# A change to a kernel

A Trainium2 kernel in raw Bass. Each change is traced through the code before it is run; then its result is given, and at the end why.

## The inputs

From the reference program:

~~~python
D_MODEL = 1024
BATCH = 1
SEQ = 256
DEPTH = 4
CTX_LEN = 256
GRID_W = 64
N_MIXERS = 3
EPS = 1e-6
NA_HEADS = 16
NA_HEAD_DIM = D_MODEL // NA_HEADS
NA_KH = 8
NA_KW = 16
NA_SCALE = NA_HEAD_DIM ** -0.5
RET_HEADS = 4
RET_QK_DIM = D_MODEL // RET_HEADS
RET_V_DIM = 2 * D_MODEL // RET_HEADS
RET_CHUNK = 128
ROPE_BASE = 10000.0
CONV_WIDTH = 31
FFN_HIDDEN = 2816
FFN_CONV_WIDTH = 3
N_NA_LAYERS = (DEPTH + 2) // 3
N_RET_LAYERS = (DEPTH + 1) // 3
N_CONV_LAYERS = DEPTH // 3
kernel_name = 'hybrid_na_retnet_conformer_dit'
F32 = jnp.float32
_drawn_inputs = setup_inputs
def setup_inputs(seed: int = 0) -> dict:
    key = jax.random.key(seed)
    ks = iter(jax.random.split(key, 48))
    D = D_MODEL
    def nrm(shape, scale):
        return jax.random.normal(next(ks), shape, F32) * scale
    base_logit = jnp.log(jnp.power(2.0, 5.0 + jnp.arange(RET_HEADS, dtype=F32)) - 1.0)
    return {
        'x': nrm((BATCH, SEQ, D), 1.0),
        'c': nrm((BATCH, D), 1.0),
        'ctx': nrm((BATCH, CTX_LEN, D), 1.0),
        'c_ctx': nrm((D,), 1.0),
        'ada_w': nrm((DEPTH, D, 6 * D), D ** -0.5),
        'ada_b': nrm((DEPTH, 6 * D), 0.02),
        'norm_mix': 1.0 + nrm((DEPTH, D), 0.1),
        'norm_ffn': 1.0 + nrm((DEPTH, D), 0.1),
        'na_w_qkv': nrm((N_NA_LAYERS, D, 3 * D), D ** -0.5),
        'na_w_o': nrm((N_NA_LAYERS, D, D), D ** -0.5),
        'na_q_gain': 1.0 + nrm((N_NA_LAYERS, NA_HEAD_DIM), 0.1),
        'na_k_gain': 1.0 + nrm((N_NA_LAYERS, NA_HEAD_DIM), 0.1),
        'na_rpb': nrm((N_NA_LAYERS, NA_HEADS, 2 * NA_KH - 1, 2 * NA_KW - 1), 0.1),
        'ret_w_q': nrm((N_RET_LAYERS, D, RET_HEADS * RET_QK_DIM), D ** -0.5),
        'ret_w_k': nrm((N_RET_LAYERS, D, RET_HEADS * RET_QK_DIM), D ** -0.5),
        'ret_w_v': nrm((N_RET_LAYERS, D, RET_HEADS * RET_V_DIM), D ** -0.5),
        'ret_w_g': nrm((N_RET_LAYERS, D, RET_HEADS * RET_V_DIM), D ** -0.5),
        'ret_w_o': nrm((N_RET_LAYERS, RET_HEADS * RET_V_DIM, D), (RET_HEADS * RET_V_DIM) ** -0.5),
        'ret_gn_gain': 1.0 + nrm((N_RET_LAYERS, RET_HEADS * RET_V_DIM), 0.1),
        'ret_decay_logit': base_logit + nrm((N_RET_LAYERS, 2, RET_HEADS), 0.1),
        'cv_w_pw1': nrm((N_CONV_LAYERS, D, 2 * D), D ** -0.5),
        'cv_b_pw1': nrm((N_CONV_LAYERS, 2 * D), 0.02),
        'cv_w_dw': nrm((N_CONV_LAYERS, CONV_WIDTH, D), CONV_WIDTH ** -0.5),
        'cv_b_dw': nrm((N_CONV_LAYERS, D), 0.02),
        'cv_ln_g': 1.0 + nrm((N_CONV_LAYERS, D), 0.1),
        'cv_ln_b': nrm((N_CONV_LAYERS, D), 0.02),
        'cv_w_pw2': nrm((N_CONV_LAYERS, D, D), D ** -0.5),
        'cv_b_pw2': nrm((N_CONV_LAYERS, D), 0.02),
        'ffn_w_up': nrm((DEPTH, D, 2 * FFN_HIDDEN), D ** -0.5),
        'ffn_w_dw': nrm((DEPTH, FFN_CONV_WIDTH, FFN_HIDDEN), FFN_CONV_WIDTH ** -0.5),
        'ffn_b_dw': nrm((DEPTH, FFN_HIDDEN), 0.02),
        'ffn_w_down': nrm((DEPTH, FFN_HIDDEN, D), FFN_HIDDEN ** -0.5),
    }
def setup_inputs(seed=0):
    import zlib
    import numpy as np
    out = dict(_drawn_inputs(seed))
    spreads = {}
    factors = {'na_q_gain': 4.091,
     'na_k_gain': 4.361,
     'na_rpb': 8.0,
     'cv_b_pw1': 8.0,
     'cv_b_dw': 8.0,
     'cv_ln_b': 8.0,
     'cv_b_pw2': 6.909,
     'ffn_b_dw': 3.375}
    for name, (base, spread) in spreads.items():
        noise = np.random.default_rng([zlib.crc32(name.encode()), seed]).standard_normal(out[name].shape)
        drawn = base * np.exp(spread * noise) if base else spread * noise
        out[name] = __import__('jax').numpy.asarray(drawn.astype(out[name].dtype))
    for name, factor in factors.items():
        out[name] = (out[name] * factor).astype(out[name].dtype)
    return out
~~~

## The kernel

This version passes the check below. Parts that the changes do not touch are left out, as marked.

~~~python
from contextlib import ExitStack
import numpy as np
import concourse.bass as bass
from concourse import mybir
F32 = mybir.dt.float32
F32R = mybir.dt.float32r
ALU = mybir.AluOpType
ACT = mybir.ActivationFunctionType
AX = mybir.AxisListType.X
P = 128
D = 1024
C = D // P
CTX = 256
SEQ = 256
T = CTX + SEQ
TB = T // P
# ... lines 17 to 101 left out
def bodies(engine, count, unroll=False):
    if unroll:
        yield from range(count)
    else:
        with engine.Fori(0, count) as i:
            yield i
def peeled(engine, count):
    yield 0, True
    if count > 1:
        with engine.Fori(1, count) as i:
            yield i, False
def build(nc, x, ada, weights, ada_in, ada_bias, gain, na_gain, rpb, na_mask, rope, decay, dist, gn_gain,
# ... lines 114 to 116 left out
    with ctx:
        def sb(name, shape, dt=F32):
            return ctx.enter_context(nc.sbuf_tensor(name, shape, dt))
        def sem(name):
            return ctx.enter_context(nc.semaphore(name))
        X = sb("X", [P, C, T])
        Hhi = sb("Hhi", [P, C, T], F32R)
        with nc.sbuf_tensor("O", [P, C, TB, P], F32) as O:
# ... lines 125 to 130 left out
        hb = sb("hb", [P, 2, T])
        total = sb("total", [P, T])
        square = sb("square", [P, 2, T])
        root = sb("root", [P, T])
        last_square = root
        diagonal = root
        token_root = sb("token_root", [P, 2 * TB])
# ... lines 138 to 150 left out
        one = sb("one", [P, P])
# ... lines 152 to 159 left out
        stats = sb("stats", [P, TB, 6])
        mv = sb("mv", [P, TB, 2])
        sd4 = sb("sd4", [P, TB])
# ... lines 163 to 165 left out
        MIXER = 2 * C * T + TB * D + NA_HEADS * 6 * GRID_W + 6 * T
        RETENTION = 2 * C * T + 4 * TB * D + 2 * DIST_W
        cv = hb
# ... lines 169 to 174 left out
        _, cos_sin = region(("cos_skip", [P, 2 * C * T + 2 * TB * D], F32), ("cos_sin", [P, 2, SEQ], F32))
        QK, V, rel, prob, probT, Qz = region(
            ("QK", [P, 2 * C, T], F32), ("V", [P, TB, D], F32), ("rel", [P, NA_HEADS, 6, GRID_W], F32),
            ("prob", [P, 2, T], F32), ("probT", [P, 2, T], F32), ("Qz", [P, 2, T], F32))
        _, rel_in = region(("na_qk", [P, 2 * C * T], F32), ("rel_in", [P, NA_HEADS // 2 * 6, GRID_W], F32))
        _, na_sq, na_root = region(("na_skip", [P, 2 * C * T + TB * D + NA_HEADS * 6 * GRID_W], F32),
                                   ("na_sq", [P, 2, T], F32), ("na_root", [P, 4, T], F32))
        QKr, Vr, On, decay_t = region(
            ("QKr", [P, 2 * C, T], F32), ("Vr", [P, TB, 2 * D], F32), ("On", [P, TB, 2 * D], F32),
# ... lines 184 to 186 left out
        _, rope_t = region(("ret_skip", [P, 2 * C * T + 2 * TB * 2 * D], F32), ("rope_t", [P, 4, SEQ], F32))
        A = [[hb[:, 0, :], square[:, 0, :], square[:, 1, :]], [hb[:, 1, :], root[:, :], total[:, :]]]
        ring = [hb[:, 0, :], hb[:, 1, :], square[:, 0, :], square[:, 1, :]]
        U, Uhi, Ulo, odd, Wc, glu_s, Dhi, Dlo, w_hi, w_lo, one_d = region(
            ("U", [P, 2, 2, CTX + 2 * CONV_PAD], F32), ("Uhi", [P, 2, 2, CTX + 2 * CONV_PAD], F32R),
            ("Ulo", [P, 2, 2, CTX + 2 * CONV_PAD], F32R), ("odd", [P, 2, T], F32), ("Wc", [P, C, T], F32),
            ("glu_s", [P, 2, T], F32), ("Dhi", [P, 2, PE_TAPS, P], F32R), ("Dlo", [P, 2, PE_TAPS, P], F32R),
            ("w_hi", [P, C, PE_TAPS], F32R), ("w_lo", [P, C, PE_TAPS], F32R), ("one_d", [P, P], F32))
        bank = [ctx.enter_context(nc.psum_tensor(f"bank{b}", [P, 512], F32)) for b in range(8)]
# ... lines 196 to 230 left out
        h_hi = sem("h_hi")
# ... lines 232 to 243 left out
        exped = sem("exped")
        p_turned = sem("p_turned")
        p_copied = sem("p_copied")
        attended = sem("attended")
        inverted = sem("inverted")
        o_stored = sem("o_stored")
        o_turned = sem("o_turned")
        rope_step = sem("rope_step")
        dist_loaded = sem("dist_loaded")
        decayed = sem("decayed")
        mask_made = sem("mask_made")
        ret_scored = sem("ret_scored")
        weighted = sem("weighted")
        ret_out = sem("ret_out")
        gn_stat = sem("gn_stat")
        gn_root = sem("gn_root")
        gn_rstd = sem("gn_rstd")
        gn_done = sem("gn_done")
        gn_turned = sem("gn_turned")
        ot_copied = sem("ot_copied")
        gate_silu = sem("gate_silu")
        y_made = sem("y_made")
        y_hi = sem("y_hi")
        glu_sigmoid = sem("glu_sigmoid")
        pads_cleared = sem("pads_cleared")
        filter_split = sem("filter_split")
        diag_made = sem("diag_made")
        u_hi = sem("u_hi")
        u_lo = sem("u_lo")
        tap_done = sem("tap_done")
# ... lines 274 to 279 stand in the diff
        ln_diagonal = sem("ln_diagonal")
        ln_spread = sem("ln_spread")
        ln_centred = sem("ln_centred")
        ln_square = sem("ln_square")
        ln_scaled = sem("ln_scaled")
        ln_silu = sem("ln_silu")
        cv_y = sem("cv_y")
        ffn_tap = sem("ffn_tap")
        gelu_done = sem("gelu_done")
# ... lines 289 to 294 stand in the diff
        pe_first = mid - PE_TAPS // 2
        pe_taps = list(range(pe_first, pe_first + PE_TAPS))
        taps = [k for k in range(CONV_W) if k not in pe_taps]
        def sum_steps(r):
            return 1 + 2 * (C - 1) + 2 * (HALVED[r] == 2)
        def sum_first(r):
            return sum(sum_steps(q) for q in range(r))
        def ctx_first(r):
            return sum(HALVED[:r])
        def upto(r, tok):
            return 2 * r + 1 if tok == CT or r == 2 * DEPTH - 1 else 2 * r + 2
        def norm_tokens(layer, part):
            return XT if layer == DEPTH - 1 and part == 1 else ALL
        def residual_end(r):
            p = layers[r // 2]
            return p["up_tile"] if r % 2 else p["mix_tile"]
        def token_blocks(tok):
            return (2, 3) if tok == XT else (0, 1) if tok == CT else (0, 1, 2, 3)
        def spread_bank(r, tok):
            return bank[7 if HALVED[r] and tok == XT else 5]
        def streams(tok):
            return 2 if tok == ALL else 1
        def shared(n):
            return n < IN_V + IN_HEADS or any(p["hosts"] and p["cond_up"] <= n < p["cond_down"] for p in layers)
        def shared_before(n):
            return sum(shared(q) for q in range(n))
        def weighed(n):
            return 2 * (n + 1) - shared_before(n + 1)
        def in_down(layer, group):
            p = layers[layer]
            return [p["cond_down"] + q for q, g in enumerate(IN_DOWN[layer > 0]) if g == group] if p["hosts"] else []
        def in_out(m):
            return [IN_V + IN_HEADS + q for q, at in enumerate(IN_O) if at == m]
        def halves(tok):
            return ((1, XT),) if tok == XT else ((0, CT), (1, XT))
        FIRST_CONSTS = [(ada_bias, bias_ada), (ones, one), (identity, ident)]
# ... lines 331 to 336 left out
        def _(sp):
# ... lines 338 to 350 left out
            for layer, p in enumerate(layers):
# ... lines 352 to 359 left out
        def _(pool):
            g = nc.gpsimd
            def clear_total(r, tok):
                if r:
                    pool.wait_ge(norm_summed, upto(r - 1, XT))
                g.memset(total[:, tok], 0.0).then_inc(sum_step, 1)
            def add_square(r, nth, c, tok):
                g.tensor_tensor(square[:, c % 2, tok], X[:, c, tok], X[:, c, tok], ALU.mult).then_inc(sum_step, 1)
                pool.wait_ge(sum_step, sum_first(r) + 2 + 2 * nth)
                g.tensor_tensor(total[:, tok], total[:, tok], square[:, c % 2, tok], ALU.add).then_inc(sum_step, 1)
# ... lines 370 to 384 left out
            def pairs_staged(layer):
# ... lines 386 to 390 left out
                for half in range(2):
# ... lines 392 to 402 left out
                    g.tensor_tensor(rel[:, some * half:some * (half + 1), :, :].rearrange("p h a k -> p (h a) k"),
                                    rel_in[:, :, ::-1],
                                    mask[:, None, :].to_broadcast([P, some * 6, GRID_W]), ALU.add)\
# ... lines 406 to 428 left out
            g.memset(eps[:, :], EPS).then_inc(c_ready, 1)
            pool.wait_ge(x_loaded, 16)
            clear_total(0, ALL)
            for c in range(C - 1):
                add_square(0, c, c, ALL)
            for layer, p in enumerate(layers):
                r = 2 * layer
                if layer % 3 == 0:
                    pairs_staged(layer)
                    out_tile = p["mix_tile"] + 24
                elif layer % 3 == 1:
                    def add(dst, a0, b0):
                        return g.tensor_tensor(dst, decay_t[:, 0, a0:a0 + CTX], decay_t[:, 1, b0:b0 + CTX], ALU.add)
                    for h in range(RET_HEADS):
                        if h:
                            pool.wait_ge(mask_made, 6 * h)
                        else:
                            pool.wait_ge(rope_step, 17)
                        g.dma_start(decay_t[:, :, :], dist).then_inc(dist_loaded, 16)
                        pool.wait_ge(decayed, 2 * h + 2)
                        for b, (left, right) in enumerate((((P, 3 * P), (3 * P, P)), ((0, 2 * P), (2 * P, 0)),
                                                           ((P, 3 * P), (0, 2 * P)))):
                            if h >= 2:
                                pool.wait_ge(ret_out, 3 * (h - 2) + b + 1)
                            add(A[h % 2][b][:, CT], *left).then_inc(mask_made, 1)
                            add(A[h % 2][b][:, XT], *right).then_inc(mask_made, 1)
                    pool.wait_ge(ret_out, 3 * RET_HEADS)
                    out_tile = p["mix_tile"] + 48
                else:
                    pool.wait_ge(norm_summed, upto(r, XT))
# ... lines 459 to 464 stand in the diff
                    with pool.Fori(0, FC // 2) as i:
                        for q in range(PER_LAP):
                            scale_weights(p["cond_up"] + q, PER_LAP, i)
                if layer < DEPTH - 1:
                    after_residual(r + 2, p["down_tile"], ALL)
        @block.tensor
        def _(pe):
            t = nc.tensor
            def three(dst, st, w, hi, lo, start, stop):
                t.matmul(dst, Whi[:, st.slot, w], hi, start=start, stop=False)
                t.matmul(dst, Whi[:, st.slot, w], lo, start=False, stop=False)
                return t.matmul(dst, Wlo[:, st.slot, w], hi, start=False, stop=stop)
            def three_moving(dst, st, w, hi, lo, start, stop):
                t.matmul(dst, hi, Whi[:, st.slot, w], start=start, stop=False)
                t.matmul(dst, lo, Whi[:, st.slot, w], start=False, stop=False)
                return t.matmul(dst, hi, Wlo[:, st.slot, w], start=False, stop=stop)
            def tile(index, static, groups, hi, lo, tok, ready=None):
                pe.wait_ge(tile_free, index + 1)
                dst, k, count = bank[static % 4], 0, sum(n for _, n in groups)
                for st, n in groups:
                    pe.wait_ge(lo_split, st.n + 1)
                    for q in range(n):
                        if ready:
                            pe.wait_ge(ready[0], ready[1] + k + 1)
                        last = three(dst[:, tok], st, slice(P * q, P * q + P), hi[:, k, tok], lo[:, k, tok],
                                     k == 0, k == count - 1)
                        k += 1
                    last.then_inc(weights_used, 1)
            def two_tiles(index, steps, tok, ready):
                pe.wait_ge(tile_free, index + 2)
                pe.wait_ge(lo_split, steps[1].n + 1)
                for k in range(C):
                    pe.wait_ge(h_ready, ready + k + 1)
                    for m in range(2):
                        last = three(bank[m][:, tok], steps[m], slice(P * k, P * k + P), Hhi[:, k, tok],
# ... lines 500 to 502 left out
            def three_tiles(index, steps, ready, r):
                def third(tok):
                    for k in range(C):
                        last = three(bank[2][:, tok], steps[2], slice(P * k, P * k + P), Hhi[:, k, tok],
# ... lines 507 to 510 left out
                for k in range(C):
                    pe.wait_ge(h_ready, ready + k + 1)
                    for m in range(2):
                        three(bank[m][:, CT], steps[m], slice(P * k, P * k + P), Hhi[:, k, CT], Hlo[:, k, CT],
# ... lines 515 to 522 left out
                for k in range(C):
                    pe.wait_ge(h_ready, ready + C + k + 1)
                    for m in range(2):
                        last = three(bank[m][:, XT], steps[m], slice(P * k, P * k + P), Hhi[:, k, XT],
# ... lines 527 to 530 left out
            def last_halves(index, tiles, groups, hi, lo, r):
                for m in tiles:
                    pe.wait_ge(tile_free, index + m + 1)
                    k, count = 0, sum(n for _, n in groups[m])
                    for st, n in groups[m]:
                        pe.wait_ge(lo_split, st.n + 1)
                        for q in range(n):
                            last = three(bank[m][:, CT], st, slice(P * q, P * q + P), hi[:, k, CT], lo[:, k, CT],
                                         k == 0, k == count - 1)
                            k += 1
                    last.then_inc(ctx_made, 1)
                done = 0
                for m in tiles:
                    k = 0
                    for st, n in groups[m]:
                        for q in range(n):
                            if done == 5:
                                norm_sum(r, CT)
                            if done == 10:
                                norm_spread(r, CT)
                            last = three(bank[9 - m][:, XT], st, slice(P * q, P * q + P), hi[:, k, XT],
                                         lo[:, k, XT], k == 0, k == count - 1)
                            k, done = k + 1, done + 1
# ... lines 554 to 562 left out
            def norm_sum(r, tok):
                pe.wait_ge(sum_step, sum_first(r + 1) - (2 if tok == CT and HALVED[r] == 2 else 0))
                blocks = token_blocks(tok)
                for b in blocks:
                    t.matmul(bank[4][:, 2 * b:2 * b + 2], total[:, P * b:P * b + P], one[:, 0:2],
                             start=b == blocks[0], stop=False)
                pe.wait_ge(last_squared, upto(r, tok))
                for b in blocks:
                    last = t.matmul(bank[4][:, 2 * b:2 * b + 2], last_square[:, P * b:P * b + P], one[:, 0:2],
                                    start=False, stop=b == blocks[-1])
                last.then_inc(norm_summed, streams(tok))
            def norm_spread(r, tok):
                pe.wait_ge(norm_diagonal, upto(r, tok))
                t.matmul(spread_bank(r, tok)[:, tok], one[:, :], diagonal[:, tok], start=True, stop=True)\
                    .then_inc(norm_rstd, streams(tok))
            def tokens_major(first, count, tile0):
                for i, peeled_off in peeled(pe, count // 2):
                    for y in range(2):
                        for b in range(TB):
                            if not peeled_off:
                                pe.wait_ge(tile_free, tile0 + b + 1 + TB * (y - 1) + 2 * TB * i)
                            elif V_BANKS[y][b] < 4:
                                pe.wait_ge(tile_free, tile0 + V_BANKS[y][b] + 1)
                        for quarter in range(4):
                            st = Step(first + 4 * y + quarter, 8, i)
                            pe.wait_ge(lo_split, st.n + 1)
                            for q in range(2):
                                k = 2 * quarter + q
                                for b in range(TB):
                                    tk = slice(P * b, P * b + P)
                                    last = three_moving(bank[V_BANKS[y][b]][:, :], st, slice(512 * q, 512 * q + 512),
                                                        Hhi[:, k, tk], Hlo[:, k, tk], k == 0, k == C - 1)
                            last.then_inc(weights_used, 1)
            def na(layer, p):
# ... lines 597 to 603 left out
                for nth, tok in ((0, ALL), (1, XT if last_layer else ALL)):
                    for i, first in peeled(pe, 2):
# ... lines 606 to 609 left out
                        for m in range(4):
                            k = 8 * nth + m + 4 * i
                            if not (together and m < 3):
                                tile(p["mix_tile"] + k, m, [(steps[m], C)], Hhi, Hlo, tok)
# ... lines 614 to 646 left out
                def pair(i, first):
                    for s in range(n_units):
                        if first and s == 0:
                            pe.wait_ge(tile_free, FREE0 + p["mix_tile"] + 2 * C + TB)
                        if first and s == 2:
                            pe.wait_ge(tile_free, FREE0 + p["mix_tile"] + 2 * C + 2 * TB)
# ... lines 653 to 679 left out
                for m in range(C if last_layer else C - 2):
                    tile(p["mix_tile"] + 24 + m, m, groups[m], Hhi, Hlo, tok)
                if not last_layer:
                    last_halves(p["mix_tile"] + 28, (2, 3), groups[4:], Hhi, Hlo, 1)
            def retention(p):
                for i, first in peeled(pe, 4):
                    if first:
                        three_tiles(p["mix_tile"], [Step(p["mix"] + m) for m in range(3)], p["mix_ready"], 2)
                    for m in range(3 if first else 0, 4):
                        tile(p["mix_tile"] + m + 4 * i, m, [(Step(p["mix"] + m, 4, i), C)], Hhi, Hlo, ALL)
                tokens_major(p["v"], 4, p["mix_tile"] + 16)
                pe.wait_ge(rope_step, 17)
                def scores(h):
                    for kb in range(TB):
# ... lines 694 to 703 left out
                def mix_values(h):
                    for kb in range(TB):
                        pe.wait_ge(weighted, 3 * h + min(kb, 2) + 1)
                        for b in range(0 if kb < 2 else 2, TB):
                            if h and kb == 0:
                                pe.wait_ge(gn_done, TB * (h - 1) + b + 1)
# ... lines 710 to 718 left out
                for h in range(RET_HEADS):
                    if h + 1 < RET_HEADS:
                        scores(h + 1)
                    else:
                        pe.wait_ge(weighted, 3 * RET_HEADS)
                        for m in range(2):
                            tile(p["mix_tile"] + 32 + m, m, [(Step(p["g"] + m), C)], Hhi, Hlo, ALL)
                    mix_values(h)
                tile(p["mix_tile"] + 34, 2, [(Step(p["g"] + 2), C)], Hhi, Hlo, ALL)
                pe.wait_ge(gn_done, TB * RET_HEADS)
                for c in range(RET_VC):
                    if c >= 4:
                        pe.wait_ge(ot_copied, c - 3)
                    for b in range(TB):
                        last = t.transpose(bank[4 + c % 4][:, P * b:P * b + P], On[:, b, P * c:P * c + P], ident[:, :])
                    last.then_inc(gn_turned, 1)
                for i, first in peeled(pe, 4):
                    for m in range(3 if first else 0, 4):
                        tile(p["mix_tile"] + 32 + m + 4 * i, m, [(Step(p["g"] + m, 4, i), C)], Hhi, Hlo, ALL)
# ... lines 738 to 742 left out
            def conv(p):
                def gated(c):
                    steps = [Step(p["mix"] + 2 * c + m) for m in range(2)]
                    if c == 0:
                        three_tiles(p["mix_tile"], steps + [steps[1].ahead(1)], p["mix_ready"], 4)
                    else:
                        for m in range(1 if c == 1 else 0, 2):
                            tile(p["mix_tile"] + 2 * c + m, 2 * c + m, [(steps[m], C)], Hhi, Hlo, ALL)
                def taps_of(c):
                    k = c % 2
                    pe.wait_ge(diag_made, c + 1)
                    pe.wait_ge(u_lo, c + 1)
                    if c >= 2:
                        pe.wait_ge(taps_summed, c - 1)
                    for n, tap in enumerate(pe_taps):
                        window = slice(tap, tap + CTX)
                        hi, lo = Uhi[:, k, :, window], Ulo[:, k, :, window]
                        dst = bank[6 + k][:, :].rearrange("p (s n) -> p s n", s=2)
                        t.matmul(dst, Dhi[:, k, n, :], hi, start=n == 0, stop=False)
                        t.matmul(dst, Dhi[:, k, n, :], lo, start=False, stop=False)
                        last = t.matmul(dst, Dlo[:, k, n, :], hi, start=False, stop=n == PE_TAPS - 1)
                    last.then_inc(conv_done, 1)
                def mean_of(c):
                    pe.wait_ge(taps_summed, c + 1)
                    last = t.matmul(bank[4][:, :], one_d[:, :], Wc[:, c, :], start=c == 0, stop=c == C - 1)
                    if c == C - 1:
                        last.then_inc(ln_stat, 1)
                gated(0)
                for c in range(C):
                    if c + 1 < C:
                        gated(c + 1)
                    taps_of(c)
# ... lines 775 to 788 stand in the diff
                        two_tiles(p["mix_tile"] + 16, [Step(p["o"] + m) for m in range(2)], ALL, p["o_ready"])
                    for m in range(2 if first else 0, 4 if first else 2):
                        tile(p["mix_tile"] + 16 + m + 4 * i, m, groups[m if first else 4 + m], Hhi, Hlo, ALL)
                last_halves(p["mix_tile"] + 20, (2, 3), groups[4:], Hhi, Hlo, 5)
            def ffn(layer, p):
                last_layer = layer == DEPTH - 1
                tok = XT if last_layer else ALL
                r = 2 * layer + 1
                if last_layer:
                    norm_sum(r, tok)
                    norm_spread(r, tok)
                for i, first in peeled(pe, FC // 2):
                    steps = [Step(p["up"] + m, 4, i) for m in range(4)]
                    if first and last_layer:
                        two_tiles(p["up_tile"], steps[:2], tok, p["ffn_ready"])
                    elif first:
                        three_tiles(p["up_tile"], steps[:3], p["ffn_ready"], r)
                    for m in range(4):
                        if not (first and m < (2 if last_layer else 3)):
                            tile(p["up_tile"] + m + 4 * i, m, [(steps[m], C)], Hhi, Hlo, tok)
                groups = [[(Step(p["down"] + 3 * m + q), DOWN[q]) for q in range(3)] for m in range(C)]
                for m in range(C if last_layer else C - 1):
                    tile(p["down_tile"] + m, m, groups[m], Ghi, Glo, tok,
                         (g_ready, 2 + FC * layer) if m == 0 else None)
                if not last_layer:
                    last_halves(p["down_tile"] + 4, (3,), groups[4:], Ghi, Glo, r + 1)
            pe.wait_ge(c_ready, 3)
            for s in range(ADA_FIRST):
                if s >= 2:
                    pe.wait_ge(rows_copied, s - 1)
# ... lines 819 to 841 left out
            for layer, p in enumerate(layers):
# ... lines 843 to 850 left out
        def _(act):
# ... lines 852 to 874 left out
            def square_last(r, tok):
# ... lines 876 to 881 left out
                a.activation(last_square[:, tok], X[:, C - 1, tok], ACT.Square).then_inc(last_squared, streams(tok))
# ... lines 883 to 887 left out
            def high(r, half, first, end):
                k0 = 2 * C * r + (C * half if r < 2 * DEPTH - 1 else 0)
                hs = XT if half else CT
                for c in range(first, end):
                    act.wait_ge(norm_scaled, k0 + c + 1)
                    a.activation(Hhi[:, c, hs], ring[c % 4][:, hs], ACT.Identity,
# ... lines 894 to 916 left out
            def na(layer, p):
# ... lines 918 to 925 left out
                for nth, tok in ((0, ALL), (1, XT if last_layer else ALL)):
                    for i in bodies(act, 2):
                        for m in range(4):
# ... lines 929 to 931 left out
                            a.activation(na_sq[:, m % 2, tok], bank[m][:, tok], ACT.Square).then_inc(qk_squared, 1)
# ... lines 933 to 985 left out
                for c in range(C):
                    act.wait_ge(o_turned, C * j + c + 1)
                    a.activation(Hhi[:, c, tok], bank[c % 4][:, tok], ACT.Copy).then_inc(h_hi, 1)
# ... lines 989 to 993 left out
            def retention(p):
# ... lines 995 to 1013 left out
                for h in range(RET_HEADS):
# ... lines 1015 to 1017 left out
                    act.wait_ge(gn_stat, 2 * TB * (h + 1))
# ... lines 1019 to 1037 left out
            def conv(p):
                def diagonals(c):
                    if c >= 2:
                        act.wait_ge(conv_done, c - 1)
                    for n in range(PE_TAPS):
                        a.activation(Dhi[:, c % 2, n, :], ident[:, :], ACT.Identity,
                                     scale=w_hi[:, c, n:n + 1].bitcast(F32))
                        last = a.activation(Dlo[:, c % 2, n, :], ident[:, :], ACT.Identity,
                                            scale=w_lo[:, c, n:n + 1].bitcast(F32))
                    last.then_inc(diag_made, 1)
                a.preload_act_table(ACT.Sigmoid)
                a.activation(w_hi[:, :, :], cvf[:, :, pe_first:pe_first + PE_TAPS], ACT.Copy).then_inc(filter_split, 1)
                act.wait_ge(filter_split, 2)
                diagonals(0)
                for c in range(C):
                    k = c % 2
                    steps = [Step(p["mix"] + 2 * c + m) for m in range(2)]
                    act.wait_ge(weights_used, steps[1].n + 1)
                    a.activation(glu_s[:, k, :], bank[2 * k + 1][:, :], ACT.Sigmoid,
                                 bias=cvb[:, 1, c:c + 1]).then_inc(glu_sigmoid, 1)
                    if c == 0:
                        split(steps[0])
                    act.wait_ge(tile_free, FREE0 + p["mix_tile"] + 2 * c + 1)
                    if c == 0:
                        act.wait_ge(pads_cleared, 6)
                    if c >= 2:
                        act.wait_ge(conv_done, c - 1)
                    a.activation(Uhi[:, k, :, CONV_PAD:CONV_PAD + CTX], U[:, k, :, CONV_PAD:CONV_PAD + CTX],
                                 ACT.Copy).then_inc(u_hi, 1)
                    for m in range(1 if c == 0 else 0, 2):
                        split(steps[m])
                    if c + 1 < C:
                        diagonals(c + 1)
# ... lines 1071 to 1080 stand in the diff
                for c in range(C):
                    act.wait_ge(ln_scaled, c + 1)
                    a.activation(hb[:, c % 2, :], hb[:, c % 2, :], ACT.Silu, bias=cvb[:, 4, c:c + 1],
                                 scale=cvb[:, 3, c:c + 1]).then_inc(ln_silu, 1)
                    act.wait_ge(ln_silu, c + 1)
                    a.activation(Hhi[:, c, :], hb[:, c % 2, :], ACT.Copy).then_inc(h_hi, 1)
                a.preload_act_table(ACT.Sqrt)
                for m in range(C - 2):
                    split(Step(p["o"] + m))
            def ffn(layer, p):
                last_layer = layer == DEPTH - 1
                tok = XT if last_layer else ALL
                a.preload_act_table(ACT.Gelu_apprx_tanh)
                if layer and p["hosts"]:
                    for n in range(COND_SLOTS):
                        load_weights(p["cond_up"] + n)
                for i in bodies(act, FC // 2):
                    for m in range(4):
                        split(Step(p["up"] + m, 4, i))
                        k = m // 2
                        act.wait_ge(tile_free, FREE0 + p["up_tile"] + m + 1 + 4 * i)
                        if m % 2 == 0:
                            a.activation(cv[:, k, tok], cv[:, k, tok], ACT.Gelu_apprx_tanh).then_inc(gelu_done, 1)
                        else:
                            a.activation(Ghi[:, k + 2 * i, tok], cv[:, k, tok], ACT.Copy).then_inc(g_hi, 1)
                        if p["hosts"] and m >= 2:
                            for q in ((0,) if m == 2 else (1, 2)):
                                sum_products(p["cond_up"] + q, PER_LAP, i)
                                reload(p["cond_up"] + q, p["cond_end"], PER_LAP, i)
                if not last_layer:
# ... lines 1111 to 1134 left out
            for layer, p in enumerate(layers):
# ... lines 1136 to 1145 left out
        def _(dve):
# ... lines 1147 to 1157 left out
            def weigh(n, spare, per=0, i=0, follows=True):
# ... lines 1159 to 1165 left out
                for q, r in enumerate((1,) if shared(n) else (0, 1)):
# ... lines 1167 to 1171 left out
            def cond_store(n, per=0, i=0):
# ... lines 1173 to 1177 left out
                v.tensor_tensor(mod_slices[:, bass.ds(k - earlier + per * i, 1), :], cond_sum[:, slot:slot + 1, :],
                                bias_slices[:, bass.ds(k + per * i, 1)].unsqueeze(2).to_broadcast([P, 1, 2]), ALU.add)\
# ... lines 1180 to 1183 left out
            def ada_store(index):
                dve.wait_ge(cols_made, index + 1)
                strips = bank[7][:, :].rearrange("p (q j r) -> p q r j", j=4, r=QUAD)[:, :, 0:2, :]
                v.tensor_reduce(ada_sum[:, :, :], strips, axis=AX, op=ALU.add).then_inc(strips_added, 1)
                dve.wait_ge(strips_added, index + 1)
                v.tensor_tensor(mod_slices[:, bass.ts(index, 4), :], ada_sum[:, :, :],
                                bias_slices[:, bass.ts(index, 4)].unsqueeze(2).to_broadcast([P, 4, 2]), ALU.add)\
# ... lines 1191 to 1201 left out
            def norm_scale(r):
                layer, part = r // 2, r % 2
                dve.wait_ge(mod_ready, MODS * layer + (5 if part else 2) * C)
                v.scalar_tensor_tensor(scale[:, part, :, :],
                                       mod[:, layer % 2, C * (3 * part + 1):C * (3 * part + 2), :],
                                       1.0, gains[:, layer, part, :].unsqueeze(2).to_broadcast([P, C, 2]),
                                       ALU.add, ALU.mult).then_inc(scale_ready, 1)
                dve.wait_ge(scale_ready, r + 1)
            def normed_chunks(r, half, first, end):
                layer, part = r // 2, r % 2
                hs = XT if half else CT
                ready = layers[layer]["ffn_ready" if part else "mix_ready"]
                ready += C * half if r < 2 * DEPTH - 1 else 0
                def low(c):
                    dve.wait_ge(h_hi, ready + c + 1)
                    v.scalar_tensor_tensor(Hlo[:, c, hs], ring[c % 4][:, hs],
                                           mod[:, layer % 2, 3 * C * part + c, half:half + 1],
                                           Hhi[:, c, hs].bitcast(F32), ALU.add, ALU.subtract).then_inc(h_ready, 1)
                if first == 0:
                    dve.wait_ge(norm_rstd, upto(r, XT if half or r == 0 else CT))
                for c in range(first, end):
                    if c >= 4:
                        dve.wait_ge(h_ready, ready + c - 3)
                    v.scalar_tensor_tensor(ring[c % 4][:, hs], X[:, c, hs], scale[:, part, c, half:half + 1],
# ... lines 1226 to 1237 left out
            def norm_halves(r, tiles, add_half, following):
                for n, c in enumerate(tiles):
# ... lines 1240 to 1258 left out
            def add_half(layer, part):
                def add(m, src, half, hs, done):
                    v.scalar_tensor_tensor(X[:, m, hs], src[:, hs], mod[:, layer % 2, C * (3 * part + 2) + m, half:half + 1],
                                           X[:, m, hs], ALU.mult, ALU.add).then_inc(done, 1)
                return add
            def residual(layer, part, src, m, tok):
                for half, hs in halves(tok):
                    gate = mod[:, layer % 2, bass.ds(C * (3 * part + 2) + m, 1), half]
                    last = v.scalar_tensor_tensor(X[:, m, hs], src[:, hs], gate, X[:, m, hs], ALU.mult, ALU.add)
                last.then_inc(tile_free, 1)
            def projected(layer, part, first, stride, tok, hosted, end=0):
                r = 2 * layer + 1 + part
                dve.wait_ge(mod_ready, MODS * layer + (6 if part else 3) * C)
                whole = C - (HALVED[r] if r < 2 * DEPTH else 0)
                for m in range(whole):
                    st = Step(first + stride * m)
                    for q in range(stride - 1):
                        split(st.ahead(q))
                        for n in hosted(stride * m + q):
                            weigh(n, hb)
                    dve.wait_ge(weights_used, st.ahead(stride - 1).n + 1)
                    residual(layer, part, bank[m % 4], m, tok)
                    split(st.ahead(stride - 1))
                    for n in hosted(stride * m + stride - 1):
                        weigh(n, hb)
                if end:
                    cond_flush(end)
                if whole < C:
                    for q in range(stride * (C - whole) - 2):
                        split(Step(first + stride * whole + q))
                    norm_halves(r, tuple(range(whole, C)), add_half(layer, part),
                                [Step(first + stride * C - 2 + n) for n in range(2)])
            def tokens_major(first, count, dst, hosts=False):
                for i in bodies(dve, count // 2):
                    for y in range(2):
                        for quarter in range(4):
                            split(Step(first + 4 * y + quarter, 8, i))
                            if hosts:
                                weigh(4 * y + quarter, hb, follows=4 * y + quarter >= COND_SLOTS)
                        dve.wait_ge(weights_used, Step(first + 4 * y + 3, 8, i).n + 1)
                        for b in range(TB):
                            v.tensor_copy(dst[:, b, bass.ts(2 * i + y, 512)], bank[V_BANKS[y][b]][:, :])\
                                .then_inc(tile_free, 1)
            def na(layer, p):
# ... lines 1303 to 1305 left out
                for nth, tok in ((0, ALL), (1, XT if last_layer else ALL)):
                    part = 1 - nth
                    def normed(m, k, i, tok):
# ... lines 1309 to 1311 left out
                        v.scalar_tensor_tensor(QK[:, C * part + m + 4 * i, tok], bank[m][:, tok],
                                               qk_gain[:, j, part:part + 1],
# ... lines 1314 to 1329 left out
                def peaks(i, u):
# ... lines 1331 to 1333 left out
                    if b >= 2:
                        a0 = 2 if b == 2 else 0
                        sx = bank[u % 4][:, XT].rearrange("p (r k) -> p r k", k=GRID_W)
                        v.tensor_tensor(sx, sx, rel[:, 2 * i + par, a0:a0 + 4, :], ALU.add).then_inc(biased, 1)
# ... lines 1338 to 1347 left out
                def pair(i, first):
                    for s in range(n_units):
# ... lines 1350 to 1354 left out
                        if layer == 0 and s == 0:
                            weigh(IN_V + i, hb)
# ... lines 1357 to 1366 left out
                for c in range(C):
                    dve.wait_ge(h_hi, p["o_ready"] + c + 1)
                    v.tensor_tensor(Hlo[:, c, tok], bank[c % 4][:, tok], Hhi[:, c, tok].bitcast(F32), ALU.subtract)\
# ... lines 1370 to 1372 left out
            def retention(p):
# ... lines 1374 to 1383 left out
                for i in bodies(dve, 4):
                    for k in range(2):
# ... lines 1386 to 1400 left out
                        v.tensor_tensor(QKr[:, j + 1, XT], rope_t[:, 1, :], rope_t[:, 3, :], ALU.add)\
# ... lines 1402 to 1411 left out
                for h in range(RET_HEADS):
# ... lines 1413 to 1415 left out
                    for b in range(TB):
                        v.bn_stats(stats[:, b, :], bank[4 + b][:, :]).then_inc(gn_stat, 1)
                    dve.wait_ge(gn_stat, 2 * TB * h + TB)
                    for b in range(TB):
# ... lines 1420 to 1423 left out
                    for b in range(TB):
# ... lines 1425 to 1440 left out
            def conv(p):
                w4 = Wc[:, :, :].rearrange("p c (s n) -> p c s n", s=2)
                z4 = odd[:, :, :].rearrange("p k (s n) -> p k s n", s=2)
                inside = slice(CONV_PAD, CONV_PAD + CTX)
                def add_pe_taps(c):
                    dve.wait_ge(conv_done, c + 1)
                    dve.wait_ge(tap_done, (len(taps) + 1) * (c + 1))
                    v.scalar_tensor_tensor(Wc[:, c, :], bank[6 + c % 2][:, :], cvb[:, 2, c:c + 1], odd[:, c % 2, :],
                                           ALU.add, ALU.add).then_inc(taps_summed, 1)
                v.tensor_scalar(one_d[:, :], one[:, :], 1.0 / D, None, ALU.mult)
# ... lines 1451 to 1454 left out
                for c in range(C):
# ... lines 1456 to 1458 left out
                    pair = glu_s[:, k, :].rearrange("p (s n) -> p s n", s=2)
                    v.scalar_tensor_tensor(U[:, k, :, inside], bank[2 * k][:, :].rearrange("p (s n) -> p s n", s=2),
                                           cvb[:, 0, c:c + 1], pair, ALU.add, ALU.mult).then_inc(tile_free, 1)
                    if c == 0:
                        split(steps[0])
                    dve.wait_ge(tile_free, FREE0 + p["mix_tile"] + 2 * c + 1)
                    dve.sem_inc(tile_free, 1)
                    done = (len(taps) + 1) * c
                    for n, tap in enumerate(taps):
                        w = cvf[:, c, tap:tap + 1]
                        acc = w4[:, c, :, :] if n % 2 == 0 else z4[:, k, :, :]
                        if n < 2:
                            v.tensor_scalar(acc, U[:, k, :, tap:tap + CTX], w, None, ALU.mult).then_inc(tap_done, 1)
                        else:
                            shift = tap - mid
                            lo, hi = max(0, -shift), min(CTX, CTX - shift)
                            dve.wait_ge(tap_done, done + n - 1)
                            v.scalar_tensor_tensor(acc[:, :, lo:hi], U[:, k, :, lo + tap:hi + tap], w, acc[:, :, lo:hi],
                                                   ALU.mult, ALU.add).then_inc(tap_done, 1)
                        if n == 1:
                            dve.wait_ge(u_hi, c + 1)
                            v.tensor_tensor(Ulo[:, k, :, inside], U[:, k, :, inside],
                                            Uhi[:, k, :, inside].bitcast(F32), ALU.subtract).then_inc(u_lo, 1)
                        if n == 3 and c or n == 8:
                            split(steps[0 if n == 3 else 1])
                        if n == 14 and c:
                            add_pe_taps(c - 1)
                    dve.wait_ge(tap_done, done + len(taps))
                    v.tensor_tensor(odd[:, k, :], odd[:, k, :], Wc[:, c, :], ALU.add).then_inc(tap_done, 1)
                add_pe_taps(C - 1)
# ... lines 1489 to 1494 stand in the diff
                v.tensor_tensor(diagonal[:, :].rearrange("p (b n) -> p b n", n=P),
                                ident[:, None, :].to_broadcast([P, TB, P]),
                                token_root[:, ::2].unsqueeze(2).to_broadcast([P, TB, P]), ALU.mult)\
                    .then_inc(ln_diagonal, 1)
                dve.wait_ge(ln_spread, 1)
                def low(c):
                    dve.wait_ge(h_hi, p["o_ready"] + c + 1)
                    v.tensor_tensor(Hlo[:, c, :], hb[:, c % 2, :], Hhi[:, c, :].bitcast(F32), ALU.subtract)\
                        .then_inc(h_ready, 1)
                for c in range(C):
                    if c >= 2:
                        dve.wait_ge(h_ready, p["o_ready"] + c - 1)
                    v.tensor_tensor(hb[:, c % 2, :], Wc[:, c, :], bank[4][:, :], ALU.mult).then_inc(ln_scaled, 1)
                    if c:
                        low(c - 1)
                low(C - 1)
                def biased_out(c, src, tok):
                    dve.wait_ge(tile_free, FREE0 + p["mix_tile"] + 16 + c - 1)
                    v.tensor_scalar(glu_s[:, c % 2, tok], src[:, tok], cvb[:, 5, c:c + 1], None, ALU.add)\
                        .then_inc(cv_y, 1)
                for c in range(C - 2):
                    st = Step(p["o"] + c)
                    dve.wait_ge(weights_used, st.n + 1)
                    biased_out(c, bank[c % 4], ALL)
                    dve.wait_ge(cv_y, c + 1)
                    residual(2, 0, glu_s[:, c % 2, :], c, ALL)
                    split(st)
                def add(c, src, half, hs, done):
                    if half == 0:
                        dve.wait_ge(tile_free, FREE0 + p["mix_tile"] + 16 + c - 1)
                    v.tensor_scalar(glu_s[:, c % 2, hs], src[:, hs], cvb[:, 5, c:c + 1], None, ALU.add)\
                        .then_inc(cv_y, 1)
                    dve.wait_ge(cv_y, c + 2 * half + 1)
                    add_half(2, 0)(c, glu_s[:, c % 2, :], half, hs, done)
                norm_halves(5, (C - 2, C - 1), add, [Step(p["o"] + C - 2 + n) for n in range(2)])
            def ffn(layer, p):
# ... lines 1531 to 1533 left out
                for i, first in peeled(dve, FC // 2):
                    for m in range(4):
# ... lines 1536 to 1538 left out
                        if m % 2 == 0:
# ... lines 1540 to 1543 left out
                            v.tensor_scalar(c3, u3, f[:, 0, 1:2], f[:, 0, 3:4], ALU.mult, ALU.add).then_inc(ffn_tap, 1)
                            dve.wait_ge(ffn_tap, 2 * FC * layer + 2 * k + 1 + 4 * i)
                            v.scalar_tensor_tensor(c3[:, :, 1:], u3[:, :, :-1], f[:, 0, 0:1], c3[:, :, 1:],
                                                   ALU.mult, ALU.add).then_inc(ffn_tap, 1)
                            dve.wait_ge(ffn_tap, 2 * FC * layer + 2 * k + 2 + 4 * i)
                            v.scalar_tensor_tensor(c3[:, :, :-1], u3[:, :, 1:], f[:, 0, 2:3], c3[:, :, :-1],
                                                   ALU.mult, ALU.add).then_inc(tile_free, 1)
# ... lines 1551 to 1559 left out
                        if p["hosts"] and m < PER_LAP:
                            weigh(p["cond_up"] + m, square, PER_LAP, i, not first)
# ... lines 1562 to 1578 left out
            for layer, p in enumerate(layers):
# ... lines 1580 to 1676 left out
~~~

## The check

Each version is built for the chip and then run in the instruction-level simulator with its race detector on. The run must end, and the outputs must be finite and agree with the reference within bounds. A version can fail by a data race, a semaphore race, a deadlock, NaN or inf, wrong values, a read of memory that it has not written, or a refusal by the build. The simulator fills memory that was never written with NaN and refuses most reads of bytes that still belong to an earlier tile.

## Change 1, to the kernel above

~~~diff
--- before.py
+++ after.py
@@ -274,6 +274,8 @@
         taps_summed = sem("taps_summed")
         conv_done = sem("conv_done")
         ln_used = sem("ln_used")
+        ln_added = sem("ln_added")
+        ln_added_too = sem("ln_added_too")
         ln_stat = sem("ln_stat")
         ln_root = sem("ln_root")
         ln_rstd = sem("ln_rstd")
@@ -289,6 +291,8 @@
         g_hi = sem("g_hi")
         g_ready = sem("g_ready")
         out_stored = sem("out_stored")
+        LN_SQUARES = [total[:, :], square[:, 0, :], square[:, 1, :], hb[:, 0, :],
+                      root[:, :], hb[:, 1, :], square[:, 0, :], square[:, 1, :]]
         FREE0 = 4
         SCORED0 = 8
         mid = CONV_W // 2
@@ -459,6 +463,12 @@
                     for t in (U, Uhi, Ulo):
                         g.memset(t[:, :, :, 0:CONV_PAD].bitcast(F32), 0.0).then_inc(pads_cleared, 1)
                         g.memset(t[:, :, :, CTX + CONV_PAD:].bitcast(F32), 0.0).then_inc(pads_cleared, 1)
+                    for c in range(1, 4):
+                        pool.wait_ge(ln_square, c + 1)
+                        if c > 1:
+                            pool.wait_ge(ln_added, c - 1)
+                        g.tensor_tensor(total[:, :], total[:, :], LN_SQUARES[c], ALU.add).then_inc(ln_added, 1)
+                    pool.wait_ge(ln_used, 1)
                     out_tile = p["mix_tile"] + 16
                 after_residual(r + 1, out_tile, norm_tokens(layer, 1))
                 if p["hosts"]:
@@ -775,14 +785,21 @@
                     if c:
                         mean_of(c - 1)
                 mean_of(C - 1)
-                for c in range(C):
-                    pe.wait_ge(ln_square, c + 1)
+                def keep_warm(count):
+                    for n in range(count):
+                        t.matmul(bank[7][:, :], Dhi[:, 0, 0, :], Dhi[:, 0, 0:4, :].rearrange("p n q -> p (n q)"),
+                                 start=True, stop=True)
+                keep_warm(30)
+                for n, (done, part) in enumerate(((ln_added, total), (ln_added_too, root))):
+                    pe.wait_ge(done, 3)
                     for b in range(TB):
-                        last = t.matmul(bank[5][:, 2 * b:2 * b + 2], square[:, c % 2, P * b:P * b + P], one[:, 0:2],
-                                        start=c == 0 and b == 0, stop=c == C - 1 and b == TB - 1)
-                    last.then_inc(ln_used, 1)
+                        last = t.matmul(bank[5][:, 2 * b:2 * b + 2], part[:, P * b:P * b + P], one[:, 0:2],
+                                        start=n == 0 and b == 0, stop=n == 1 and b == TB - 1)
+                last.then_inc(ln_used, 1)
+                keep_warm(6)
                 pe.wait_ge(ln_diagonal, 1)
                 t.matmul(bank[4][:, :], one[:, :], diagonal[:, :], start=True, stop=True).then_inc(ln_spread, 1)
+                keep_warm(14)
                 groups = [[(Step(p["o"] + m), C)] for m in range(C)]
                 for i, first in ((0, True), (1, False)):
                     if first:
@@ -1071,10 +1088,10 @@
                 a.preload_act_table(ACT.Sqrt)
                 for c in range(C):
                     act.wait_ge(ln_centred, c + 1)
-                    if c >= 2:
-                        act.wait_ge(ln_used, c - 1)
-                    a.activation(square[:, c % 2, :], Wc[:, c, :], ACT.Square).then_inc(ln_square, 1)
-                act.wait_ge(ln_used, C)
+                    if c >= 6:
+                        act.wait_ge(ln_added, c - 5)
+                    a.activation(LN_SQUARES[c], Wc[:, c, :], ACT.Square).then_inc(ln_square, 1)
+                act.wait_ge(ln_used, 1)
                 a.activation(token_root[:, :], bank[5][:, 0:2 * TB], ACT.Sqrt, bias=eps[:, :], scale=1.0 / D)\
                     .then_inc(ln_root, 1)
                 a.preload_act_table(ACT.Silu)
@@ -1489,6 +1506,11 @@
                 dve.wait_ge(ln_stat, 1)
                 for c in range(C):
                     v.tensor_tensor(Wc[:, c, :], Wc[:, c, :], bank[4][:, :], ALU.subtract).then_inc(ln_centred, 1)
+                for c in range(5, C):
+                    dve.wait_ge(ln_square, c + 1)
+                    if c > 5:
+                        dve.wait_ge(ln_added_too, c - 5)
+                    v.tensor_tensor(root[:, :], root[:, :], LN_SQUARES[c], ALU.add).then_inc(ln_added_too, 1)
                 dve.wait_ge(ln_root, 1)
                 v.reciprocal(token_root[:, :], token_root[:, :]).then_inc(ln_rstd, 1)
                 dve.wait_ge(ln_rstd, 1)
~~~

### Trace

1. Hunks in order.
   - New semaphores `ln_added` and `ln_added_too`.
   - `LN_SQUARES`: total, sq0, sq1, hb0, root, hb1, sq0, sq1 for c=0..7.
   - Pool: three adds into `total`, then a wait for `ln_used` 1.
   - PE: `keep_warm` matmuls read `Dhi` and write bank 7. The bank 5 sum now reads `total` and `root`, and `ln_used` rises once.
   - ACT: squares go to `LN_SQUARES[c]`, with waits on `ln_added` from c=6 and one wait on `ln_used` 1.
   - DVE: three adds into `root`, counted by `ln_added_too`.

2. Names and shapes. `total`, `square`, `hb` and `root` are allocated above the list. Every entry is a [P, 512] fp32 view in SBUF, which matches `Wc[:, c, :]`. Pool's `tensor_tensor` touches SBUF only, so its lack of PSUM access is not met. The aliases are `cv = hb`, `last_square = root` and `diagonal = root`, plus `A` and `ring`, which span the same four buffers. No SBUF is added.

3. Is each square written before it is added?
   - Pool c=1 waits `ln_square` 2: ACT has finished total (c=0) and sq0 (c=1). `ln_added` becomes 1.
   - Pool c=2 waits `ln_square` 3 and `ln_added` 1, then adds sq1. Pool c=3 waits 4 and 2, then adds hb0. `ln_added` ends at 3.
   - DVE c=5 waits `ln_square` 6, which covers root (c=4) and hb1 (c=5). c=6 waits 7 and `ln_added_too` 1; c=7 waits 8 and 2. `ln_added_too` ends at 3.
   - `total` holds squares 0..3 and `root` holds 4..7, so all eight chunks are counted once. Each in-place add waits for the one before it, so the same-engine read after write is covered.

4. Is a slot reused too early? ACT c=6 overwrites sq0, whose reader is Pool c=1; `ln_added` must be c-5 = 1. ACT c=7 overwrites sq1, whose reader is Pool c=2; the wait is for 2. Both match. Slots 0, 3, 4 and 5 are used once by ACT.

5. Do older accesses to these buffers collide with the first ACT writes? ACT c=0 waits `ln_centred` 1, which DVE raises after waiting `ln_stat` 1, raised by PE at the end of `mean_of(7)`. PE's reads of `total`, `last_square` and `diagonal` for norm 4 precede that in its queue, and MATMULs complete in program order by the Trainium skill's TensorE page. DVE's `ring` reads finished before the gated tiles that needed `h_ready`. Pool's earlier writes of `total` were awaited by PE through `sum_step`. These chains reach ACT.

6. Later users of `total`. `after_residual(r + 1, ...)` is not printed in full, but `clear_total` only waits for an older `norm_summed`, already reached. Could its memset hit `total` while PE reads it? The added `pool.wait_ge(ln_used, 1)` stands before the call, and `ln_used` rises on PE's last bank 5 matmul. That closes it for `total`, and also for `square`: DVE's reads of sq0 and sq1 precede `ln_added_too` 3, which PE awaited.

7. Later users of `root` and `hb`. DVE writes `diagonal` after `ln_root`; ACT raises that after `ln_used` 1, so PE has finished reading root. DVE writes hb0 after `ln_spread`; PE raised that after awaiting `ln_added` 3, so Pool's read of hb0 is finished. hb1 was read by DVE itself, with completion carried through `ln_added_too`.

8. Bank 5. n=0, b=0 has start and clears the bank's bits. b=1,2,3 find clear bits on columns 2..7 and overwrite. n=1 accumulates on all eight columns, and stop is on the last matmul. No other group opens in bank 5 between them, since `keep_warm` uses bank 7. ACT reads after `ln_used` 1.

9. Bank 7. Its last outside reader is `add_pe_taps(7)` on DVE, reading `bank[6 + 1]` and raising `taps_summed` to 8. `mean_of(7)` makes PE wait for 8 before `keep_warm(30)`. Later printed uses of bank 7 are PE writes first: `bank[9 - m]` for m=2 with a new start, and `spread_bank`. Engines reading those wait on PE increments that come after the warm matmuls in PE order. During the warm matmuls DVE reads bank 4 and ACT reads bank 5. `ada_store` reads bank 7 too, but the printed conv body has no call of it.

10. `Dhi` as both operands. Slot 0 is last written by `diagonals(6)`, making `diag_made` 7; PE waited for 8 in `taps_of(7)`. Taps 0..3 are written, as F32R and finite. Moving width is 4 × 128 = 512, one bank, and the four rows are contiguous. This needs PE_TAPS ≥ 4, and its value is left out; `n == 14` only shows PE_TAPS ≤ 16. The results in bank 7 are never used. Could another layout of the region overwrite `Dhi` during `keep_warm(14)`? After `ln_spread`, DVE and ACT write `hb`, `Hhi`, `Hlo`, `Whi`, `Wlo`, `glu_s` and `X` in the printed conv body. FFN writes to G wait for up tiles that PE issues later.

11. Cycles. ACT c=7 needs `ln_added` 2, which needs `ln_square` 3, already raised. DVE needs `ln_square` 8 after issuing all eight `ln_centred`. PE needs 3 and 3. ACT then gets `ln_used` 1, DVE gets `ln_root`, and PE gets `ln_diagonal`. Pool reaches its adds after the pads, with nothing between that another engine awaits from later Pool code. No cycle forms.

12. Semaphore counts. `ln_added` has only Pool increments, `ln_added_too` only DVE's, and `ln_used` one from PE. The old waits for `ln_used` C and c-1 are gone with the old increments. Conv runs for layer 2 alone, so absolute thresholds are enough.

13. Weighing. The riskiest new access is the reuse of `total` for squares beside the FFN norm's clearing of it, closed by `pool.wait_ge(ln_used, 1)`. The next is bank 7 under `keep_warm`, closed by the `taps_summed` wait in `mean_of(7)`. What remains open is the unprinted PE_TAPS and unseen helper lines. The forecast is that the version passes.

Verdict before the run: it passes the check (chance of passing: 89 in 100).

### Result

The version passed the check. It also gave the right result on a Trainium2 chip.

## Why change 1 passed

A near version failed with a data race:

~~~text
RaceCondition: Single-core race (core 0)
WRITE(Hhi) without proper synchronization with prior op READ(Hhi) which is PE instruction #7552, but this WRITE is only synchronized with PE instructions through #7538.
Prior Instruction I-7173 :  PE Matmult out=[dt.float32@bank7_set:[[512, 128], [1, 512]]] in=[dt.float32r@Hhi_set:[[4096, 128], [1, 512]], dt.float32r@Hhi_set:[[4096, 128], [1, 128]]] start_tensor_calc=True stop_tensor_calc=True tile_size=(128, 128) tile_position=(0, 0) 
[cut]
~~~

From that version to this one:

~~~diff
--- before.py
+++ after.py
@@ -788,5 +788,6 @@
                 def keep_warm(count):
                     for n in range(count):
-                        t.matmul(bank[7][:, :], Hhi[:, 0, 0:P], Hhi[:, 0, :], start=True, stop=True)
+                        t.matmul(bank[7][:, :], Dhi[:, 0, 0, :], Dhi[:, 0, 0:4, :].rearrange("p n q -> p (n q)"),
+                                 start=True, stop=True)
                 keep_warm(30)
                 for n, (done, part) in enumerate(((ln_added, total), (ln_added_too, root))):
~~~

The place where this could most easily have broken is `keep_warm(14)`. It follows the matmul that raises `ln_spread`, and no PE increment stands between that matmul and the last warm one.

That increment releases DVE: `dve.wait_ge(ln_spread, 1)`, then `ln_scaled`. ACT follows with Silu and `a.activation(Hhi[:, c, :], hb[:, c % 2, :], ACT.Copy)`. ACT may therefore write `Hhi` chunk 0 while the warm matmuls still run.

The near version read `Hhi[:, 0, :]` there. Its message says that the write is ordered only through PE #7538 while the read is #7552. The gap is 14, the count of `keep_warm(14)`. #7538 is thus likely the `ln_spread` matmul and #7552 the last warm one. The printed pair is a PE read and an `Hhi` write, and the ACT copy is the likely writer.

The passing version reads `Dhi` slot 0. Its last writer is `diagonals(6)`, and PE has passed `pe.wait_ge(diag_made, c + 1)` with 8 before the first warm matmul. No printed conv line writes `Dhi` after that. Bank 7 is free because `mean_of(7)` waits for `taps_summed` 8, after DVE's last read.

The rule comes from the code and the message: an increment covers PE work up to its own matmul, not the reads issued after it.

The trace in hindsight. The forecast was right. Step 10 decided it. It found the last writer of slot 0, the wait that covers it, and that `Hhi` is among the buffers written after `ln_spread`, which is the near version's fault. Step 9 closed bank 7. Step 13 ranks `total` and bank 7 as the riskiest places and leaves `Dhi` out, though step 10 had closed it. Among the matters that rested on left-out lines are the value of `PE_TAPS` and the body of `after_residual`. The passing run settles that the slice `0:4` builds with 512 moving columns, and that no unprinted access races with `total`, `Dhi` or bank 7 in the simulator.

To carry over. When filler matmuls are added behind the matmul whose increment releases other engines, follow that increment to every read and write it permits, and check that the filler's operands are not among the writes and that its bank is among neither.
